# A change to a kernel

A Trainium2 kernel in raw Bass. Each change is traced through the code before it is run; then its result is given, and at the end why.

## The inputs

From the reference program:

~~~python
D_MODEL = 1024
BATCH = 1
SEQ = 256
DEPTH = 2
N_CONV_LAYERS = DEPTH // 2
N_MLA_LAYERS = DEPTH - N_CONV_LAYERS
CONV_WIDTH = 3
V_HEAD_DIM = 128
N_HEADS = D_MODEL // V_HEAD_DIM
QK_NOPE_DIM = 128
QK_ROPE_DIM = 64
KV_LORA_RANK = D_MODEL // 4
Q_LORA_RANK = 3 * D_MODEL // 8
D_FF = -(-8 * D_MODEL // (3 * 256)) * 256
ROPE_THETA = 10000.0
RMS_EPS = 1e-6
Q_BLOCK = 128
DEPTH_2 = 1
CHUNK = 64
LEFT_CHUNKS = 8
A_HEADS = 8
A_HEAD_DIM = 64
A_WIDTH = A_HEADS * A_HEAD_DIM
REL_CLIP = 128
B_HEADS = 4
B_HEAD_DIM = 128
B_WIDTH = B_HEADS * B_HEAD_DIM
CONV_K = 4
PEER_HEADS = 8
N_KEYS = 128
N_EXPERTS = N_KEYS * N_KEYS
PEER_TOPK = 16
D_KEY = 256
PEER_BLOCK = 128
EPS = 1e-6
IN_SIZES = [A_WIDTH, A_WIDTH, A_WIDTH, 2 * B_WIDTH, B_WIDTH, B_WIDTH, B_HEADS, B_HEADS, D_MODEL, D_MODEL]
IN_COLS = sum(IN_SIZES)
_drawn_inputs = setup_inputs
def setup_inputs(seed=0):
    out = dict(first_inputs(seed))
    for name, value in second_inputs(seed + 1).items():
        if name != "x":
            out[name + "_2"] = value
    return out
def setup_inputs(seed=0):
    import zlib
    import numpy as np
    out = dict(_drawn_inputs(seed))
    spreads = {}
    factors = {'conv_ffn_norm_g': 5.12,
     'kv_norm_g': 8.0,
     'kv_latent_norm_g': 8.0,
     'mla_norm_g': 8.0,
     'mla_q_norm_g': 8.0,
     'mla_ffn_norm_g': 5.635,
     'b_ada_2': 3.042,
     'norm1_g_2': 8.0,
     'conv_b_2': 200.0,
     'b_igate_2': 64.0,
     'rel_bias_2': 8.0,
     'mlstm_norm_g_2': 29.341,
     'norm2_g_2': 21.28,
     'final_g_2': 21.281}
    for name, (base, spread) in spreads.items():
        noise = np.random.default_rng([zlib.crc32(name.encode()), seed]).standard_normal(out[name].shape)
        drawn = base * np.exp(spread * noise) if base else spread * noise
        out[name] = __import__('jax').numpy.asarray(drawn.astype(out[name].dtype))
    for name, factor in factors.items():
        out[name] = (out[name] * factor).astype(out[name].dtype)
    return out
~~~

## The kernel

This version passes the check below. Parts that the changes do not touch are left out, as marked.

~~~python
from contextlib import ExitStack
import numpy as np
import concourse.bass as bass
from concourse import mybir
ALU = mybir.AluOpType
ACT = mybir.ActivationFunctionType
F32 = mybir.dt.float32
F32R = mybir.dt.float32r
U32 = mybir.dt.uint32
I32 = mybir.dt.int32
AX = mybir.AxisListType.X
P = 128
T = 256
TB = T // P
D = 1024
DC = D // P
FF = 2816
FT = FF // P
HEADS = 8
NOPE, ROPE = 128, 64
# ... lines 21 to 35 left out
RING = 3
LEAD = 2
STAGES = [("conv_in", 3 * DC), ("conv_out", DC), ("ffn1", 3 * FT), ("latent", 7), ("uq", 6), ("ukv", 4),
          ("attn_out", DC), ("ffn2", 3 * FT), ("proj", 45), ("branch", DC), ("mix_out", DC),
          ("peer_q", 2 * PH), ("peer", 2 * NK)]
FIRST = {}
BLOCKS = 0
# ... lines 43 to 48 stand in the diff
GAIN = {}
GAINS = 0
for _name, _count in [("conv", DC), ("ffn1", DC), ("kv", DC), ("mla", DC), ("kvlat", KC), ("qlat", QC), ("ffn2", DC),
                      ("final", DC), ("norm1", DC), ("norm2", DC), ("final2", DC), ("mlstm", BH), ("c", DC),
                      ("b_ada", 6 * DC), ("conv_w", CW * DC), ("conv2_w", CK * 2 * BH), ("conv2_b", 2 * BH),
                      ("inv_freq", 1)]:
    GAIN[_name] = GAINS
    GAINS += _count
def block_no(const, trip=None, per_trip=1):
    return (const, trip, per_trip)
def number(block):
    const, trip, per_trip = block
    return const if trip is None else const + trip * (RING * per_trip)
def lap(block):
    const, trip, per_trip = block
    return const // RING if trip is None else const // RING + trip * per_trip
def after(block, k):
    return (block[0] + k,) + block[1:]
def wait(eng, sem, value):
    if isinstance(value, int) and value <= 0:
        return
    eng.wait_ge(sem, value)
# ... lines 71 to 77 left out
for _name, _count in [("ident", P), ("iota", P), ("ones", P), ("mask", 3 * P), ("upto", P), ("past0", P + 1),
# ... lines 79 to 81 left out
def build(nc, stream, ada, gains, consts, positions, x_in, band_bias, gate_bias, sub_keys, out, put_off):
    with ExitStack() as ctx:
        place = [(nc.sbuf_base + 63) // 64 * 64]
        def sem(name):
            return ctx.enter_context(nc.semaphore(name))
        def sb(name, shape, dt=F32):
            t = nc.alloc_sbuf_tensor_at(name, shape, dt, offset=place[0])
            place[0] += (int(np.prod(shape[1:])) * 4 + 31) // 32 * 32
            assert place[0] <= nc.sbuf_usable_end, (name, place[0])
            return t
# ... lines 92 to 97 left out
        gv = sb("gv", [P, GAINS])
        mod = sb("mod", [P, 6 * DC])
# ... lines 100 to 103 left out
        csilu = sb("csilu", [P, DC])
# ... lines 105 to 117 left out
        place[0] = max(arena, peer_at + 8 * P * 4 * 2)
        gates = sb("gates", [P, T, NK])
        place[0] = arena
        yh = sb("yh", [P, DC, T], F32R)
        yl = sb("yl", [P, DC, T], F32R)
# ... lines 123 to 129 stand in the diff
        pr = sb("pr", [P, 2, T])
        pt = sb("pt", [P, 2, 3 * P])
        stat = sb("stat", [P, 4, 2 * AH])
        place[0] = shared
# ... lines 134 to 146 left out
        qn = sb("qn", [P, HEADS, T])
        qpe = sb("qpe", [P, 2, 2, T])
        kn = sb("kn", [P, HEADS, T])
        vm = sb("vm", [P, TB, HEADS, NOPE])
# ... lines 151 to 190 left out
        wk = ctx.enter_context(nc.psum_tensor("wk", [P, 4, 512], F32))
# ... lines 192 to 203 left out
        summed = sem("summed")
        rooted = sem("rooted")
# ... lines 206 to 227 left out
        turned = sem("turned")
        pt_ready = sem("pt_ready")
        mixed = sem("mixed")
        mixed_hi = sem("mixed_hi")
# ... lines 232 to 238 stand in the diff
        mod_ready = sem("mod_ready")
        proj_dve = sem("proj_dve")
        proj_act = sem("proj_act")
        sigmoids = sem("sigmoids")
# ... lines 243 to 285 left out
        def const(name):
            a, b = CONST[name]
            return cst[:, a:b]
        def gain(name, k=0):
            return gv[:, GAIN[name] + k:GAIN[name] + k + 1]
# ... lines 291 to 296 left out
        added = {name: i * DC for i, name in enumerate(["conv_out", "ffn1", "attn_out", "ffn2", "mix_out", "peer"])}
        def attention_base(kind):
            return 0 if kind == "latent" else HEADS
# ... lines 300 to 302 left out
        def _(sp):
            for half in range(2):
                sp.dma_start(h[:, half * 4:half * 4 + 4], x_in[:, half * 4:half * 4 + 4]).then_inc(x_landed[half], 16)
            for n in range(RING):
                sp.dma_start(raw[:, n], stream[n]).then_inc(raw_in[n], 16)
            with sp.Fori(1, BLOCKS // RING) as i:
# ... lines 309 to 314 left out
                sp.dma_start(raw[:, n % RING], stream[n]).then_inc(raw_in[n % RING], 16)
            sp.wait_ge(scaled, scaled_before("final2") + DC)
            sp.dma_start(out, sq[:]).then_inc(out_sent, 16)
            sp.wait_ge(out_sent, 16)
# ... lines 319 to 349 stand in the diff
            p0 = FIRST["peer"]
            pool.wait_ge(lo_ready, p0 + LEAD)
            with pool.Fori(0, EARLY // RING) as t:
                for k in range(RING):
# ... lines 354 to 359 left out
            with pool.Fori(0, EARLY // RING - 1) as t:
# ... lines 361 to 365 left out
        def _(pe):
# ... lines 367 to 374 left out
            def features(blk, bank, ah, al, first_wait=None):
                ready(blk)
                for c in range(DC):
                    if first_wait is not None:
                        pe.wait_ge(normed, first_wait + c + 1)
                    mm = three(wk[:, bank, 0:T], piece(wh, blk, c * P, c * P + P), piece(wl, blk, c * P, c * P + P),
                               ah[:, c], al[:, c], c == 0, c == DC - 1)
                mm.then_inc(block_used, 1)
            def tokens(blk, bank, ah, al, n, first_wait=None):
                ready(blk)
                for c in range(DC):
                    if first_wait is not None:
                        pe.wait_ge(normed, first_wait + c + 1)
                    for b in range(TB):
                        mm = three(wk[:, bank, b * P:b * P + n], ah[:, c, b * P:(b + 1) * P], al[:, c, b * P:(b + 1) * P],
                                   piece(wh, blk, c * P, c * P + n), piece(wl, blk, c * P, c * P + n),
                                   c == 0 and b == 0, c == DC - 1, skip=True)
                mm.then_inc(block_used, 1)
# ... lines 393 to 400 stand in the diff
                if c == n - 1:
                    mm.then_inc(summed, 1)
            def norm_sums(name, first=0):
                for c in range(first, NORMS[NORM_NO[name]][1]):
# ... lines 405 to 407 left out
            def conv_tile(c, blk, first):
                wait(pe, gate_copied, c)
                features(blk, 0, xh, xl, normed_before("conv") if first else None)
                wait(pe, gated, c)
                features(after(blk, 1), 1, xh, xl)
                wait(pe, conved, c)
                features(after(blk, 2), 2, xh, xl)
            conv_tile(0, block_no(0), True)
            with pe.Fori(1, DC) as c:
                conv_tile(c, block_no(0, c), False)
            def add_out(stage, ah, al, done, count, norm):
                for c in range(DC):
                    blk = block_no(FIRST[stage] + c)
                    if c == 0:
                        pe.wait_ge(done, count)
                    wait(pe, res_add, added[stage] + c - 2 if c >= RING else 0)
                    features(blk, blk[0] % RING, ah, al)
                    if c >= 2:
# ... lines 426 to 431 stand in the diff
                def w2(blk, j, start, stop):
                    ready(blk)
                    pe.wait_ge(hid_lo, base + j + 1)
                    for o in range(DC):
                        mm = three(acc_tile(o), piece(wh, blk, o * P, o * P + P), piece(wl, blk, o * P, o * P + P),
                                   hidh[:], hidl[:], start and o % 2 == 0, stop, skip=True)
                    mm.then_inc(block_used, 1)
                b0 = first % RING
                features(block_no(first), b0, xh, xl, normed_before(norm))
                features(block_no(first + 1), (b0 + 1) % RING, xh, xl)
                def triple(j, blk, start):
                    pe.wait_ge(silu_ready, base + j)
                    features(blk, b0, xh, xl)
                    pe.wait_ge(hid_ready, base + j)
                    features(after(blk, 1), (b0 + 1) % RING, xh, xl)
                    w2(after(blk, 2), j - 1, start, False)
                triple(1, block_no(first + 2), True)
                with pe.Fori(2, FT) as j:
                    triple(j, block_no(first - 1, j), False)
                w2(block_no(first + 3 * FT - 1), FT - 1, False, True)
            ffn("ffn1", "ffn1", 0)
            norm_sums("mla")
            base = normed_before("mla")
            for k in range(7):
                blk = block_no(FIRST["latent"] + k)
                wait(pe, lat_read, k - 2)
# ... lines 458 to 467 left out
            for k in range(6):
                blk = block_no(FIRST["uq"] + k)
                wait(pe, uq_read, k - 2)
                ready(blk)
                for t in range(2):
                    for c in range(QC):
                        at = (t * QC + c) * P
                        mm = three(wk[:, k % RING, t * T:(t + 1) * T], piece(wh, blk, at, at + P), piece(wl, blk, at, at + P),
# ... lines 476 to 481 left out
            for k in range(4):
                blk = block_no(FIRST["ukv"] + k)
                wait(pe, ukv_read, k - 1)
                ready(blk)
                b = 2 * (k % 2)
                if k < 2:
                    for t in range(4):
                        for c in range(KC):
                            at = c * 512 + t * P
                            mm = three(wk[:, b + t // 2, (t % 2) * T:(t % 2 + 1) * T], piece(wh, blk, at, at + P),
                                       piece(wl, blk, at, at + P), lath[:, c], latl[:, c], c == 0, c == KC - 1)
                else:
                    for t in range(TB):
                        for c in range(KC):
                            mm = three(wk[:, b + t], lath[:, c, t * P:(t + 1) * P], latl[:, c, t * P:(t + 1) * P],
# ... lines 497 to 503 stand in the diff
                        pe.wait_ge(masked, TB * (h0 + i))
                        r = AHD * (i % 2)
                        for b in range(TB):
                            mm = pe.matmul(wk[:, 3, b * P:b * P + (b + 1) * P], qa[r:r + AHD, i // 2, b * P:(b + 1) * P],
# ... lines 508 to 510 left out
                    for b in range(TB):
                        n = (b + 1) * P
                        unit = TB * (h0 + i) + b
                        wait(pe, masked, unit - 2)
                        bank = wk[:, unit % 3, 0:n]
# ... lines 516 to 521 left out
                def turn(i):
                    n = h0 + i
                    wait(pe, pt_ready, n - 1)
                    for b in range(TB):
                        pe.wait_ge(probs, TB * n + b + 1)
                        for k in range(b + 1):
                            at = (b + k) * P
                            mm = pe.transpose(acc[:, n % 2, at:at + P], pr[:, b, k * P:(k + 1) * P], const("ident"))
                    mm.then_inc(turned, 1)
                def mix(i):
                    n = h0 + i
                    pe.wait_ge(pt_ready, n + 1)
                    if kind == "latent":
                        wait(pe, mixed_lo, i - 1)
# ... lines 536 to 539 left out
                    else:
                        r = AHD * (i % 2)
                        bank = 2 + (i // 2) % 2
                        wait(pe, mixed_lo, HEADS + i // 2 - 1 if i >= 4 else 0)
# ... lines 544 to 549 left out
                for i in range(HEADS):
                    if kind == "band":
                        beside(i, 0)
                    if i + 1 < HEADS:
                        scores(i + 1)
# ... lines 555 to 578 stand in the diff
            def proj(k):
                blk = block_no(FIRST["proj"] + k)
                bank = blk[0] % RING
                if k == 0:
                    tokens(blk, bank, xh, xl, 2 * BH, base)
                elif 9 <= k < 17:
# ... lines 585 to 590 left out
                    for b in range(TB):
                        for c in range(2):
                            mm = three(wk[:, b], xh[:, 2 * s + c, b * P:(b + 1) * P], xl[:, 2 * s + c, b * P:(b + 1) * P],
# ... lines 594 to 607 left out
            def m_scores(unit):
                i, b = divmod(unit, TB)
                n = (b + 1) * P
                pe.wait_ge(decays, i + 1)
                if b == 0:
                    pe.matmul(acc[:, 0, 0:P + 1], const("upto"), rr[:, 0, 0:P + 1], start=True, stop=True)
                else:
                    pe.matmul(acc[:, 0, 0:T + 1], const("upto"), rr[:, 1], start=True, stop=False, skip_group_check=True)
                    pe.matmul(acc[:, 0, 0:P + 1], const("ones"), rr[:, 0, 0:P + 1], start=False, stop=True,
# ... lines 617 to 620 left out
            for unit in range(TB * BH):
                i, b = divmod(unit, TB)
                proj(13 + 2 * unit)
                pe.wait_ge(weighted, unit + 1)
                for k in range(b + 1):
                    mm = pe.transpose(acc[:, 2, k * P:(k + 1) * P], sv[:, k * P:(k + 1) * P], const("ident"))
# ... lines 627 to 633 left out
                wait(pe, m_out, unit)
# ... lines 635 to 639 left out
            for i in range(BH):
                wait(pe, m_gated, i - 1)
                for b in range(TB):
                    mm = pe.transpose(acc[:, i % 2, b * P:(b + 1) * P], hb[:, b, i], const("ident"))
                mm.then_inc(m_turned, 1)
            pe.wait_ge(m_gated, BH)
            def two_more(i, half):
                if 30 + 2 * i + half < 45:
                    proj(30 + 2 * i + half)
            attention("band", two_more)
            pe.wait_ge(mixed_lo, HEADS + AH // 2)
            pe.wait_ge(m_lo, BH)
            pe.wait_ge(proj_act, 30)
            for k in range(DC):
                blk = block_no(FIRST["branch"] + k)
                ready(blk)
                wait(pe, branch_sum, k - 1)
                for s in range(2):
                    for c in range(4):
                        at = (4 * s + c) * P
                        mm = three(wk[:, 2 * (k % 2) + s, 0:T], piece(wh, blk, at, at + P), piece(wl, blk, at, at + P),
                                   yh[:, 4 * s + c], yl[:, 4 * s + c], c == 0, c == 3)
                mm.then_inc(block_used, 1)
            add_out("mix_out", xh, xl, branch_lo, DC, "peer")
            base = normed_before("peer")
            for k in range(2 * PH):
                blk = block_no(FIRST["peer_q"] + k)
                wait(pe, qp_ready, k - 2)
# ... lines 668 to 670 left out
            for n in range(4 * TB):
                b, g = divmod(n, 4)
                wait(pe, key_read, n - 3)
# ... lines 674 to 677 left out
            p0 = FIRST["peer"]
# ... lines 679 to 684 left out
            with pe.Fori(1, EARLY_CHOICE // RING - 1) as t:
                for k in range(RING):
                    early(t * RING + k, k, block_no(p0 + k, t))
            for i in range(EARLY_CHOICE - RING, EARLY_CHOICE):
                if i == EARLY_CHOICE - 1:
                    pe.wait_ge(keys_ready, TB)
                    pe.wait_ge(key_read, 4 * TB)
                    for b in range(TB):
                        for s in range(3):
                            mm = pe.transpose(acc[:, b, s * P:(s + 1) * P], key[:, b, s].rearrange("p h k -> p (h k)"),
                                              const("ident"))
# ... lines 696 to 748 left out
        def _(sc_e):
            def hi(blk):
                n = number(blk)
                sc_e.wait_ge(raw_in[blk[0] % RING], (lap(blk) + 1) * 16)
                wait(sc_e, block_used, n - (RING - 1))
# ... lines 754 to 760 left out
            def square(name, c, src, src_sem=None, src_base=0):
                if c == 0:
                    wait(sc_e, normed, normed_before(name))
# ... lines 764 to 766 left out
            def norm(name, src, src_sem=None, src_base=0, splits=(), first=0):
                n = NORMS[NORM_NO[name]][1]
                sc0 = scaled_before(name)
                nc.scalar.preload_act_table(ACT.Sqrt)
                for c in range(first, n):
                    square(name, c, src, src_sem, src_base)
                sc_e.wait_ge(summed, NORM_NO[name] + 1)
                nc.scalar.activation(sd[:], wk[:, 3, 0:T], ACT.Sqrt, bias=cols[:, 0:1], scale=1.0 / (n * P)
                                     ).then_inc(rooted, 1)
                for s, (dst, off, b) in enumerate(splits):
                    for c in range(n):
                        sc_e.wait_ge(scaled, sc0 + s * n + c + 1)
                        if b is None:
                            ins = nc.scalar.activation(dst[:, off + c], sq[:, c], ACT.Copy)
                        else:
                            ins = nc.scalar.activation(dst[:, off + c], sq[:, c], ACT.Identity,
                                                       bias=mod[:, b * DC + c:b * DC + c + 1])
                        ins.then_inc(normed_hi, 1)
            sc_e.dma_start(gv[:], gains).then_inc(const_in, 16)
# ... lines 786 to 795 left out
            nc.scalar.activation(csilu[:], gv[:, GAIN["c"]:GAIN["c"] + DC], ACT.Silu).then_inc(csilu_ready, 1)
# ... lines 797 to 799 left out
            def conv_tile(c, blk):
                ahead(blk)
                used(blk)
                wait(sc_e, gated, c)
                nc.scalar.activation(gc[:], wk[:, 0, 0:T], ACT.Copy).then_inc(gate_copied, 1)
# ... lines 805 to 807 left out
                dst = yh[:, c] if isinstance(c, int) else yh[:, bass.ds(c, 1)].rearrange("p a t -> p (a t)")
                nc.scalar.activation(dst, cv[:, 2], ACT.Copy).then_inc(conved_hi, 1)
# ... lines 810 to 812 left out
            def add_out(stage, norm_name):
                for c in range(DC):
                    ahead(block_no(FIRST[stage] + c))
                    if c >= 1:
                        square(norm_name, c - 1, h, res_add, added[stage])
            add_out("conv_out", "ffn1")
            def ffn(stage, norm_name, turn, res):
                first = FIRST[stage]
                base = turn * FT
                b0 = first % RING
                norm(norm_name, h, res_add, res, splits=[(xh, 0, None)], first=DC - 1)
                def silu(blk, j):
                    used(blk)
                    wait(sc_e, hid_ready, base + j)
                    nc.scalar.activation(sg[:], wk[:, b0, 0:T], ACT.Silu).then_inc(silu_ready, 1)
                def split_hid(j, used_before):
                    sc_e.wait_ge(hid_ready, base + j + 1)
                    sc_e.wait_ge(block_used, used_before)
                    nc.scalar.activation(hidh[:], hid[:], ACT.Copy).then_inc(hid_hi, 1)
                ahead(block_no(first))
                silu(block_no(first), 0)
                ahead(block_no(first + 1))
                def triple(j, blk):
                    ahead(blk)
                    split_hid(j - 1, number(blk))
                    silu(blk, j)
                    ahead(after(blk, 1))
                    ahead(after(blk, 2))
                triple(1, block_no(first + 2))
                with sc_e.Fori(2, FT) as j:
                    triple(j, block_no(first - 1, j))
                last = block_no(first + 3 * FT - 1)
                split_hid(FT - 1, number(last))
                ahead(last)
# ... lines 847 to 857 left out
            def attention(kind, beside=None):
                h0 = attention_base(kind)
                def exps(i):
                    for b in range(TB):
                        sc_e.wait_ge(masked, TB * (h0 + i) + b + 1)
                        wait(sc_e, turned, h0 + i)
                        nc.scalar.activation(pr[:, b, 0:(b + 1) * P], sc[:, b, 0:(b + 1) * P], ACT.Exp,
                                             bias=stat[:, 0, TB * i + b:TB * i + b + 1],
                                             accum_out=stat[:, 1, TB * i + b:TB * i + b + 1]).then_inc(expd, 1)
                def keep_hi(j):
                    if kind == "latent":
                        sc_e.wait_ge(mixed, j + 1)
                        nc.scalar.activation(yh[:, j], acc[:, 2 + j % 2, 0:T], ACT.Copy).then_inc(mixed_hi, 1)
                    elif j % 2 == 1:
                        sc_e.wait_ge(mixed, h0 + j + 1)
                        nc.scalar.activation(yh[:, j // 2], acc[:, 2 + (j // 2) % 2, 0:T], ACT.Copy).then_inc(mixed_hi, 1)
                exps(0)
                for i in range(HEADS):
                    if beside:
                        beside(i, 0)
                    n = h0 + i
                    sc_e.wait_ge(turned, n + 1)
                    wait(sc_e, mixed, n - 1)
                    nc.scalar.activation(pt[:, n % 2], acc[:, n % 2, 0:3 * P], ACT.Copy).then_inc(pt_ready, 1)
                    if i + 1 < HEADS:
                        exps(i + 1)
                    if beside:
                        beside(i, 1)
                    if i >= 1:
                        keep_hi(i - 1)
                keep_hi(HEADS - 1)
# ... lines 889 to 893 left out
            def proj(k):
# ... lines 895 to 903 left out
                if k in (12, 16):
                    dst = vb[:].rearrange("p b h d -> p b (h d)") if k == 12 else va[:].rearrange("p b h d -> p b (h d)")
                    nc.scalar.activation(dst, wk[:, 0:2], ACT.Copy).then_inc(proj_act, 1)
                elif k < 25:
                    dst = qa[:, k - 17] if k < 21 else ka[:, k - 21]
                    nc.scalar.activation(dst, src, ACT.Copy).then_inc(proj_act, 1)
                else:
                    dst = ob[:, k - 25] if k < 29 else (ga if k < 37 else gb)[:, (k - 29) % DC]
                    nc.scalar.activation(dst, src, ACT.Tanh, scale=0.5).then_inc(proj_act, 1)
                    sc_e.wait_ge(proj_act, k - 14)
                    nc.scalar.activation(dst, dst, ACT.Copy, scale=0.5, bias=0.5).then_inc(sigmoids, 1)
# ... lines 915 to 929 left out
            for unit in range(TB * BH):
# ... lines 931 to 934 left out
                wait(sc_e, m_mixed, unit)
# ... lines 936 to 955 left out
            for k in range(2 * PH):
# ... lines 957 to 959 left out
                nc.scalar.activation(qp[:, k], wk[:, blk[0] % RING, 0:T], ACT.Copy).then_inc(qp_ready, 1)
# ... lines 961 to 966 left out
            def activate(blk, i, k):
                used(blk)
                nc.scalar.activation(acts[:, k], wk[:, k, 0:T], ACT.Gelu_apprx_tanh).then_inc(act_ready, 1)
# ... lines 970 to 1028 left out
            def later(blk, i, k):
# ... lines 1030 to 1032 left out
                nc.scalar.activation(acts[:, k], wk[:, k, 0:T], ACT.Gelu_apprx_tanh).then_inc(act_ready, 1)
# ... lines 1034 to 1042 left out
            with sc_e.Fori(0, (NK - 2 - EARLY) // RING - 1) as t:
# ... lines 1044 to 1049 left out
            norm("final2", h, res_add, 5 * DC)
        @block.vector
        def _(dve):
            v = nc.vector
            done = [0]
            def chain(ins):
                done[0] += 1
                ins.then_inc(step, 1)
                dve.wait_ge(step, done[0])
# ... lines 1059 to 1068 left out
            def norm(name, src, splits=(), dst=None):
                n = NORMS[NORM_NO[name]][1]
                sc0, hi0 = scaled_before(name), normed_before(name)
                dve.wait_ge(rooted, NORM_NO[name] + 1)
                wait(dve, scaled, sc0)
                wait(dve, normed, hi0)
                chain(v.reciprocal(rs[:], sd[:]))
                def scale(g, c, to):
                    v.scalar_tensor_tensor(out=to, in0=src[:, c], scalar=g(c), in1=rs[:], op0=ALU.mult,
                                           op1=ALU.mult).then_inc(scaled, 1)
                if dst is not None:
                    for c in range(n):
                        scale(dst[0], c, dst[1][:, c])
                    return
                for s, (g, th, tl, off, shift) in enumerate(splits):
                    def rest(c):
                        dve.wait_ge(normed_hi, hi0 + s * n + c + 1)
                        a, b = sq[:, c], th[:, off + c].bitcast(F32)
                        if shift is None:
                            ins = v.tensor_tensor(tl[:, off + c], a, b, ALU.subtract)
                        else:
                            ins = v.scalar_tensor_tensor(out=tl[:, off + c], in0=a, in1=b, op0=ALU.add, op1=ALU.subtract,
                                                         scalar=mod[:, shift * DC + c:shift * DC + c + 1])
                        ins.then_inc(normed, 1)
                    for c in range(n):
                        if s > 0:
                            dve.wait_ge(normed, hi0 + (s - 1) * n + c + 1)
                        scale(g, c, sq[:, c])
                        if c >= 1:
                            rest(c - 1)
                    rest(n - 1)
            def gain_of(name):
                return lambda c: gain(name, c)
# ... lines 1102 to 1112 left out
            norm("conv", h, splits=[(gain_of("conv"), xh, xl, 0, None)])
            chain(v.tensor_copy(ang[:, 0], pos_i[:]))
            chain(v.tensor_scalar(ang[:, 1], ang[:, 0], gain("inv_freq"), None, ALU.mult))
            chain(v.tensor_scalar(ang[:, 2], ang[:, 1], float(1 / (2 * np.pi)), ROUND, ALU.mult, ALU.add))
            chain(v.tensor_scalar(ang[:, 2], ang[:, 2], -ROUND, None, ALU.add))
            for k, part in enumerate(TWO_PI_PARTS):
                chain(v.scalar_tensor_tensor(out=ang[:, 1], in0=ang[:, 2], scalar=-part, in1=ang[:, 1],
                                             op0=ALU.mult, op1=ALU.add))
# ... lines 1121 to 1123 left out
            def conv_tile(c, blk):
# ... lines 1125 to 1127 left out
                w0 = GAIN["conv_w"]
                taps = gv[:, w0:w0 + CW * DC]
# ... lines 1130 to 1133 left out
                wait(dve, conv_step, c * CW)
                wait(dve, conved_lo, c)
                v.tensor_tensor(z[:, CW - 1:], gc[:], wk[:, 1, 0:T], ALU.mult).then_inc(gated, 1)
# ... lines 1137 to 1140 left out
                v.scalar_tensor_tensor(out=cv[:, 1], in0=z[:, 1:T + 1], scalar=at(taps, 1, CW), in1=cv[:, 0],
                                       op0=ALU.mult, op1=ALU.add).then_inc(conv_step, 1)
                dve.wait_ge(conv_step, c * CW + 2)
                v.scalar_tensor_tensor(out=cv[:, 0], in0=z[:, 2:T + 2], scalar=at(taps, 2, CW), in1=cv[:, 1],
                                       op0=ALU.mult, op1=ALU.add).then_inc(conv_step, 1)
# ... lines 1146 to 1148 left out
                v.tensor_tensor(cv[:, 2], cv[:, 0], wk[:, 2, 0:T], ALU.mult).then_inc(conved, 1)
                dve.wait_ge(conved_hi, c + 1)
                tile = (lambda t: t[:, c]) if isinstance(c, int) else \
                    (lambda t: t[:, bass.ds(c, 1)].rearrange("p a t -> p (a t)"))
                v.tensor_tensor(tile(yl), cv[:, 2], tile(yh).bitcast(F32), ALU.subtract).then_inc(conved_lo, 1)
# ... lines 1154 to 1163 stand in the diff
                        ins = v.tensor_tensor(h[:, c], h[:, c], src, ALU.add)
                    else:
                        ins = v.scalar_tensor_tensor(out=h[:, c], in0=src, scalar=factor(c), in1=h[:, c], op0=ALU.mult,
# ... lines 1167 to 1173 stand in the diff
                norm(norm_name, h, splits=[(gain_of(norm_name), xh, xl, 0, None)])
                def product(blk, j):
                    used(blk)
                    dve.wait_ge(silu_ready, base + j + 1)
                    wait(dve, hid_lo, base + j)
                    v.tensor_tensor(hid[:], sg[:], wk[:, (b0 + 1) % RING, 0:T], ALU.mult).then_inc(hid_ready, 1)
                def rest(j):
                    dve.wait_ge(hid_hi, base + j + 1)
                    v.tensor_tensor(hidl[:], hid[:], hidh[:].bitcast(F32), ALU.subtract).then_inc(hid_lo, 1)
                ahead(block_no(first))
                ahead(block_no(first + 1))
                product(block_no(first + 1), 0)
                def triple(j, blk):
                    ahead(blk)
                    rest(j - 1)
# ... lines 1189 to 1204 stand in the diff
                blk = block_no(FIRST["latent"] + k)
                ahead(blk)
                used(blk)
                b = blk[0] % RING
                if k < 2:
                    v.tensor_copy(lat[:, k], wk[:, b, 0:T]).then_inc(lat_read, 1)
                elif k == 3:
                    x1, x2 = wk[:, (b - 1) % RING, 0:T], wk[:, b, 0:T]
# ... lines 1213 to 1219 left out
                    v.tensor_tensor(kpe[:, 1], rt[:, 1, T:2 * T], rt[:, 0, T:2 * T], ALU.add).then_inc(lat_read, 1)
                elif k > 3:
                    v.tensor_copy(lat[:, KC + k - 4], wk[:, b, 0:T]).then_inc(lat_read, 1)
            norm("qlat", lat[:, KC:], splits=[(gain_of("qlat"), lath, latl, KC, None)])
            for k in range(6):
                blk = block_no(FIRST["uq"] + k)
                ahead(blk)
                if k == 0:
                    norm("kvlat", lat, splits=[(gain_of("kvlat"), lath, latl, 0, None)])
                used(blk)
                b = k % RING
                if k < 4:
                    v.tensor_copy(qn[:, 2 * k:2 * k + 2], wk[:, b].rearrange("p (a t) -> p a t", a=2)).then_inc(uq_read, 1)
                elif k == 5:
                    x1 = wk[:, (b - 1) % RING].rearrange("p (a t) -> p a t", a=2)
                    x2 = wk[:, b].rearrange("p (a t) -> p a t", a=2)
                    dve.wait_ge(lat_read, 7)
                    for s in range(2):
# ... lines 1238 to 1245 left out
                        ins = v.tensor_tensor(qpe[:, 1, s], rt[:, 1, T:2 * T], rt[:, 0, T:2 * T], ALU.add)
                        chain(ins)
                    v.engine_nop().then_inc(uq_read, 2)
            for k in range(4):
                blk = block_no(FIRST["ukv"] + k)
# ... lines 1251 to 1253 left out
                if k < 2:
                    v.tensor_copy(kn[:, 4 * k:4 * k + 4].rearrange("p a t -> p (a t)"),
                                  wk[:, b:b + 2].rearrange("p a t -> p (a t)")).then_inc(ukv_read, 1)
                else:
                    a = 4 * (k - 2)
                    v.tensor_copy(vm[:, :, a:a + 4].rearrange("p b a d -> p b (a d)"), wk[:, b:b + 2]).then_inc(ukv_read, 1)
            v.engine_nop().then_inc(trig, 1)
            def attention(kind, beside=None):
                h0 = attention_base(kind)
                def mask(i, b):
# ... lines 1264 to 1266 left out
                    wait(dve, expd, unit - 1)
                    if kind == "latent":
                        m, scale, src = const("mask")[:, b * P:b * P + n], MLA_SCALE, wk[:, unit % 3, 0:n]
                    else:
                        m, scale, src = bias[:, i, b * P:b * P + n], AHD ** -0.5, wk[:, 3, b * P:b * P + n]
                    chain(v.scalar_tensor_tensor(out=sc[:, b, 0:n], in0=src, scalar=scale, in1=m,
                                                 op0=ALU.mult, op1=ALU.add))
# ... lines 1274 to 1287 left out
                for i in range(HEADS + 1):
                    if beside and i < HEADS:
                        beside(i, 0)
                    if i + 1 < HEADS:
                        softmax(i + 1)
                    if beside and i < HEADS:
                        beside(i, 1)
                    if i >= 1:
                        j = i - 1
                        if kind == "latent":
                            dve.wait_ge(mixed_hi, j + 1)
                            v.tensor_tensor(yl[:, j], acc[:, 2 + j % 2, 0:T], yh[:, j].bitcast(F32), ALU.subtract
                                            ).then_inc(mixed_lo, 1)
                        elif j % 2 == 1:
# ... lines 1302 to 1318 stand in the diff
                blk = block_no(FIRST["proj"] + k)
                ahead(blk)
                if k == 0:
                    dve.wait_ge(band_in, 48)
                    used(blk)
                    for b in range(TB):
                        ins = v.tensor_tensor(gt[:, b], wk[:, blk[0] % RING, b * P:b * P + 2 * BH], gbias[:], ALU.add)
# ... lines 1326 to 1329 left out
                elif k < 9:
                    used(blk)
                    c = k - 1
                    w0 = GAIN["conv2_w"] + CK * c
                    wait(dve, conv2, k - 1)
                    v.tensor_copy(u[:, CK - 1:], wk[:, blk[0] % RING, 0:T]).then_inc(proj_dve, 1)
                    dve.wait_ge(proj_dve, k + 1)
                    chain(v.tensor_scalar(uc[:, 0], u[:, 0:T], gv[:, w0:w0 + 1], gain("conv2_b", c), ALU.mult, ALU.add))
                    for t in range(1, CK):
                        if t == CK - 1:
                            wait(dve, silu2, k - 1)
                        ins = v.scalar_tensor_tensor(out=uc[:, t], in0=u[:, t:t + T], scalar=gv[:, w0 + t:w0 + t + 1],
                                                     in1=uc[:, t - 1], op0=ALU.mult, op1=ALU.add)
# ... lines 1343 to 1356 left out
            ident, past = const("ident"), (const("past0"), const("past1"))
            chain(v.memset(rr[:], 0.0))
            def m_decays(i):
                wait(dve, decay_sums, TB * i)
                for b in range(TB):
                    n = (b + 1) * P
                    chain(v.tensor_scalar(rr[:, b, 0:n + 1], past[b], gt[:, b, BH + i:BH + i + 1], None, ALU.mult))
                    ins = v.scalar_tensor_tensor(out=rr[:, b, b * P + 1:n + 1], in0=ident, scalar=gt[:, b, i:i + 1],
                                                 in1=rr[:, b, b * P + 1:n + 1], op0=ALU.mult, op1=ALU.add)
# ... lines 1366 to 1369 left out
            def m_weigh(unit):
# ... lines 1371 to 1376 left out
                chain(v.tensor_tensor(dm[:, 1:n + 1], acc[:, 0, 1:n + 1], const("mask")[:, b * P:b * P + n], ALU.add))
# ... lines 1378 to 1389 left out
            for unit in range(TB * BH):
                i, b = divmod(unit, TB)
# ... lines 1392 to 1409 left out
            for i in range(BH):
                dve.wait_ge(m_turned, i + 1)
                wait(dve, m_lo, i - 1)
                wait(dve, m_hi, i - 1)
# ... lines 1414 to 1417 left out
            attention("band", lambda i, half: proj(30 + 2 * i + half) if 30 + 2 * i + half < 45 else None)
            dve.wait_ge(sigmoids, 20)
            for k in range(DC):
                blk = block_no(FIRST["branch"] + k)
# ... lines 1422 to 1424 left out
                v.tensor_tensor(uc[:, 0], ga[:, k], wk[:, b, 0:T], ALU.mult).then_inc(step, 1)
                done[0] += 1
                chain(v.tensor_tensor(uc[:, 1], gb[:, k], wk[:, b + 1, 0:T], ALU.mult))
                wait(dve, branch_lo, k)
                v.tensor_tensor(uc[:, 2], uc[:, 0], uc[:, 1], ALU.add).then_inc(branch_sum, 1)
                dve.wait_ge(branch_hi, k + 1)
                v.tensor_tensor(xl[:, k], uc[:, 2], xh[:, k].bitcast(F32), ALU.subtract).then_inc(branch_lo, 1)
            add_out("mix_out", columns(mod, 2 * DC))
            norm("peer", h, splits=[(columns(modg[:, 1]), xh, xl, 0, 3)])
# ... lines 1434 to 1499 left out
            def weigh(i, k, key_1):
                wait(dve, w_hi, i)
                wait(dve, w_lo, i)
# ... lines 1503 to 1550 left out
            for c in range(DC):
                v.scalar_tensor_tensor(out=h[:, c], in0=acc_tile(c), scalar=mod[:, 5 * DC + c:5 * DC + c + 1], in1=h[:, c],
                                       op0=ALU.mult, op1=ALU.add).then_inc(res_add, 1)
# ... lines 1554 to 1559 left out
def kernel(x, positions, conv_norm_g, conv_w_in, conv_w, conv_w_out, conv_ffn_norm_g, conv_ffn_w13, conv_ffn_w2,
# ... lines 1561 to 1571 left out
    def ffn(w13, w2):
        gu = pieces(f(w13)[0]).reshape(2, FT, P, 1024)
        o = f(w2)[0].reshape(FT, P, D)
        order = [gu[0, 0], gu[1, 0]]
        for j in range(1, FT):
            order += [gu[0, j], gu[1, j], o[j - 1]]
        return np.stack(order + [o[FT - 1]])
    blocks.append(ffn(conv_ffn_w13, conv_ffn_w2))
    dkv = f(w_dkv)
    half = ROPE // 2
# ... lines 1582 to 1646 left out
~~~

## The check

Each version is built for the chip and then run in the instruction-level simulator with its race detector on. The run must end, and the outputs must be finite and agree with the reference within bounds. A version can fail by a data race, a semaphore race, a deadlock, NaN or inf, wrong values, a read of memory that it has not written, or a refusal by the build. The simulator fills memory that was never written with NaN and refuses most reads of bytes that still belong to an earlier tile.

## Change 1, to the kernel above

~~~diff
--- before.py
+++ after.py
@@ -43,6 +43,7 @@
 for _name, _count in STAGES:
     FIRST[_name] = BLOCKS
     BLOCKS += _count
+MOD_BANK = (FIRST["ffn2"] + 2) % RING
 NORMS = [("conv", DC, 1), ("ffn1", DC, 1), ("mla", DC, 2), ("qlat", QC, 1), ("kvlat", KC, 1), ("ffn2", DC, 1),
          ("final", DC, 0), ("mix", DC, 1), ("peer", DC, 1), ("final2", DC, 0)]
 NORM_NO = {n: i for i, (n, _, _) in enumerate(NORMS)}
@@ -123,7 +124,6 @@
         sq = sb("sq", [P, DC, T])
         ada_acc = sb("ada_acc", [P, 6, D])
         ada_w = sb("ada_w", [P, 2, D])
-        ada_p = sb("ada_p", [P, D])
         shared = place[0]
         place[0] = arena + 2 * 8192
         sc = sb("sc", [P, 2, T])
@@ -232,7 +232,6 @@
         mixed_lo = sem("mixed_lo")
         ada_in = [sem("ada_in0"), sem("ada_in1")]
         csilu_ready = sem("csilu_ready")
-        ada_scaled = sem("ada_scaled")
         ada_added = sem("ada_added")
         ada_done = sem("ada_done")
         mod_summed = sem("mod_summed")
@@ -319,31 +318,11 @@
         @block.gpsimd
         def _(pool):
             pool.wait_ge(csilu_ready, 1)
-            def load(n):
-                part, k = divmod(n, DC)
-                pool.dma_start(ada_w[:, n % 2], ada[k * P:(k + 1) * P, part * D:(part + 1) * D]).then_inc(ada_in[n % 2], 16)
-            def load_next(n):
-                if n + 2 < 6 * DC:
-                    load(n + 2)
-            load(0)
-            load(1)
             for n in range(6 * DC):
                 part, k = divmod(n, DC)
-                pool.wait_ge(ada_in[n % 2], (n // 2 + 1) * 16)
-                if k == 0:
-                    pool.tensor_scalar(ada_acc[:, part], ada_w[:, n % 2], csilu[:, k:k + 1], None, ALU.mult
-                                       ).then_inc(ada_scaled, 1)
-                    pool.wait_ge(ada_scaled, n + 1)
-                    load_next(n)
-                else:
-                    wait(pool, ada_added, part * (DC - 1) + k - 1)
-                    pool.tensor_scalar(ada_p[:], ada_w[:, n % 2], csilu[:, k:k + 1], None, ALU.mult
-                                       ).then_inc(ada_scaled, 1)
-                    pool.wait_ge(ada_scaled, n + 1)
-                    load_next(n)
-                    pool.tensor_tensor(ada_acc[:, part], ada_acc[:, part], ada_p[:], ALU.add).then_inc(ada_added, 1)
-            pool.wait_ge(ada_added, 6 * (DC - 1))
-            pool.wait_ge(mod_summed, 1)
+                wait(pool, ada_added, n - 1)
+                pool.dma_start(ada_w[:, n % 2], ada[k * P:(k + 1) * P, part * D:(part + 1) * D]).then_inc(ada_in[n % 2], 16)
+            pool.wait_ge(mod_summed, 6)
             pool.dma_start(bias[:], band_bias).then_inc(band_in, 16)
             pool.dma_start(sk[:], sub_keys).then_inc(band_in, 16)
             pool.dma_start(gbias[:], gate_bias).then_inc(band_in, 16)
@@ -393,8 +372,6 @@
             def norm_sum(name, c):
                 if c == 0:
                     wait(pe, rooted, NORM_NO[name])
-                    if name == "ffn2":
-                        pe.wait_ge(mod_ready, 1)
                 pe.wait_ge(squares, squares_before(name) + c + 1)
                 n = NORMS[NORM_NO[name]][1]
                 mm = pe.matmul(wk[:, 3, 0:T], const("ones"), sq[:, c], start=c == 0, stop=c == n - 1)
@@ -426,6 +403,12 @@
                         norm_sum(norm, c - 2)
                 norm_sums(norm, DC - 2)
             add_out("conv_out", yh, yl, conved_lo, DC, "ffn1")
+            def mod_sums(part):
+                pe.wait_ge(ada_added, (part + 1) * DC)
+                for j in range(part * DC, (part + 1) * DC):
+                    mm = pe.matmul(wk[:, MOD_BANK, j:j + 1], ada_acc[:, part, (j % DC) * P:(j % DC + 1) * P],
+                                   const("ones")[:, 0:1], start=True, stop=True)
+                mm.then_inc(mod_summed, 1)
             def ffn(stage, norm, turn):
                 first = FIRST[stage]
                 base = turn * FT
@@ -497,7 +480,7 @@
                                        piece(wh, blk, c * 512, c * 512 + 512), piece(wl, blk, c * 512, c * 512 + 512),
                                        c == 0, c == KC - 1)
                 mm.then_inc(block_used, 1)
-            def attention(kind, beside):
+            def attention(kind, beside=None):
                 h0 = attention_base(kind)
                 def scores(i):
                     if kind == "band":
@@ -555,24 +538,19 @@
                     turn(i)
                     if kind == "band":
                         beside(i, 1)
-                    else:
-                        beside(i)
                     if i >= 1:
                         mix(i - 1)
                 mix(HEADS - 1)
             pe.wait_ge(ukv_read, 4)
             pe.wait_ge(trig, 3)
-            pe.wait_ge(ada_added, 6 * (DC - 1))
-            def mod_sums(i):
-                for j in range(6 * i, 6 * i + 6):
-                    mm = pe.matmul(wk[:, 3, j:j + 1], ada_acc[:, j // DC, (j % DC) * P:(j % DC + 1) * P],
-                                   const("ones")[:, 0:1], start=True, stop=True)
-                if i == HEADS - 1:
-                    mm.then_inc(mod_summed, 1)
-            attention("latent", mod_sums)
+            attention("latent")
             add_out("attn_out", yh, yl, mixed_lo, HEADS, "ffn2")
+            for part in range(4):
+                mod_sums(part)
             ffn("ffn2", "ffn2", 1)
             norm_sums("final")
+            for part in range(4, 6):
+                mod_sums(part)
             norm_sums("mix")
             pe.wait_ge(mod_ready, 1)
             base = normed_before("mix")
@@ -1154,10 +1132,22 @@
             conv_tile(0, block_no(0))
             with dve.Fori(1, DC) as c:
                 conv_tile(c, block_no(0, c))
-            def add_out(stage, factor=None):
+            def ada_piece(n):
+                part, k = divmod(n, DC)
+                dve.wait_ge(ada_in[n % 2], (n // 2 + 1) * 16)
+                if k == 0:
+                    v.tensor_scalar(ada_acc[:, part], ada_w[:, n % 2], csilu[:, k:k + 1], None, ALU.mult
+                                    ).then_inc(ada_added, 1)
+                else:
+                    dve.wait_ge(ada_added, n)
+                    v.scalar_tensor_tensor(out=ada_acc[:, part], in0=ada_w[:, n % 2], scalar=csilu[:, k:k + 1],
+                                           in1=ada_acc[:, part], op0=ALU.mult, op1=ALU.add).then_inc(ada_added, 1)
+            def add_out(stage, factor=None, beside=None):
                 for c in range(DC):
                     blk = block_no(FIRST[stage] + c)
                     ahead(blk)
+                    if beside:
+                        beside(c)
                     used(blk)
                     src = wk[:, blk[0] % RING, 0:T]
                     if factor is None:
@@ -1167,7 +1157,7 @@
                                                      op1=ALU.add)
                     ins.then_inc(res_add, 1)
             add_out("conv_out")
-            def ffn(stage, norm_name, turn):
+            def ffn(stage, norm_name, turn, pieces_of):
                 first = FIRST[stage]
                 base = turn * FT
                 b0 = first % RING
@@ -1189,16 +1179,18 @@
                     ahead(after(blk, 1))
                     product(after(blk, 1), j)
                     ahead(after(blk, 2))
-                triple(1, block_no(first + 2))
-                with dve.Fori(2, FT) as j:
-                    triple(j, block_no(first - 1, j))
+                for j in range(1, FT):
+                    triple(j, block_no(first + 3 * j - 1))
+                    if j <= len(pieces_of):
+                        ada_piece(pieces_of[j - 1])
                 last = block_no(first + 3 * FT - 1)
                 rest(FT - 1)
                 ahead(last)
                 used(last)
                 for c in range(DC):
                     v.tensor_tensor(h[:, c], h[:, c], acc_tile(c), ALU.add).then_inc(res_add, 1)
-            ffn("ffn1", "ffn1", 0)
+            dve.wait_ge(csilu_ready, 1)
+            ffn("ffn1", "ffn1", 0, range(0, 21))
             norm("mla", h, splits=[(gain_of("kv"), xh, xl, 0, None), (gain_of("mla"), yh, yl, 0, None)])
             dve.wait_ge(trig, 2)
             for k in range(7):
@@ -1302,17 +1294,23 @@
                             dve.wait_ge(mixed_hi, HEADS + j // 2 + 1)
                             v.tensor_tensor(yl[:, j // 2], acc[:, 2 + (j // 2) % 2, 0:T], yh[:, j // 2].bitcast(F32),
                                             ALU.subtract).then_inc(mixed_lo, 1)
-            attention("latent")
-            dve.wait_ge(mod_summed, 1)
-            chain(v.tensor_tensor(mod[:], wk[:, 3, 0:6 * DC], gv[:, GAIN["b_ada"]:GAIN["b_ada"] + 6 * DC], ALU.add))
+            def piece_of_head(i, half):
+                if half == 1:
+                    ada_piece(21 + i)
+            attention("latent", piece_of_head)
+            def piece_of_block(c):
+                if c in (1, 3, 5):
+                    ada_piece(29 + c // 2)
+            add_out("attn_out", beside=piece_of_block)
+            ffn("ffn2", "ffn2", 1, range(32, 6 * DC))
+            norm("final", h, dst=(gain_of("final"), h))
+            dve.wait_ge(mod_summed, 6)
+            chain(v.tensor_tensor(mod[:], wk[:, MOD_BANK, 0:6 * DC], gv[:, GAIN["b_ada"]:GAIN["b_ada"] + 6 * DC], ALU.add))
             for s, name in enumerate(["norm1", "norm2"]):
                 part = mod[:, (3 * s + 1) * DC:(3 * s + 2) * DC]
                 chain(v.scalar_tensor_tensor(out=modg[:, s], in0=part, scalar=1.0,
                                              in1=gv[:, GAIN[name]:GAIN[name] + DC], op0=ALU.add, op1=ALU.mult))
             v.engine_nop().then_inc(mod_ready, 1)
-            add_out("attn_out")
-            ffn("ffn2", "ffn2", 1)
-            norm("final", h, dst=(gain_of("final"), h))
             chain(v.memset(u[:, 0:CK - 1], 0.0))
             norm("mix", h, splits=[(columns(modg[:, 0]), xh, xl, 0, 0)])
             def proj(k):
~~~

### Trace

1. Hunks in order.
- `MOD_BANK = (FIRST["ffn2"] + 2) % RING`: new PSUM bank number in `wk`.
- `ada_p` and the semaphore `ada_scaled` are removed.
- GpSimd: only DMAs into `ada_w[:, n % 2]` remain, gated by `ada_added`; the `bias`, `sk`, `gbias` loads wait for `mod_summed` 6.
- PE `norm_sum`: the `mod_ready` wait for "ffn2" is removed.
- PE `mod_sums(part)`: 8 matmuls into `wk[:, MOD_BANK, j:j + 1]`, one increment per part.
- PE `attention`: no `beside` for "latent"; parts 0-3 come after `add_out("attn_out")`, parts 4-5 after `norm_sums("final")`.
- DVE: `ada_piece` writes `ada_acc`; `ffn` is unrolled; pieces are spread over four places; the `mod` block moves behind `norm("final")`.

2. Bank number. `FIRST`: conv_in 0, conv_out 24, ffn1 32, latent 98, uq 105, ukv 111, attn_out 115, ffn2 123. So `b0 = 123 % 3 = 0`, ffn2 uses banks 0 and 1 plus `acc_tile`, and `MOD_BANK = 125 % 3 = 2`.

3. Piece count. ffn1 runs j = 1..21 and issues pieces 0..20. Attention calls `beside(i, 1)` for i = 0..7: pieces 21..28. `piece_of_block` at c = 1, 3, 5 gives 29, 30, 31. ffn2 has `range(32, 48)`, j = 1..16: pieces 32..47. All 48 appear once, in order. The unrolled block number `first + 3j - 1` equals the old `first - 1 + j * 3`; slot and lap agree, because the constant only gains multiples of 3.

4. `ada_w` ring. Load n waits for `ada_added >= n - 1`, meaning pieces 0..n-2 are complete; piece n-2 is the last reader of slot n % 2. n = 0, 1: no wait. n = 2: value 1, piece 0 done. n = 47: value 46, piece 45 done. Each slot has its own semaphore with one DMA in flight; piece n waits for `(n // 2 + 1) * 16`: 16, 16, 32, up to 384. One engine increments `ada_added`. For k > 0, `dve.wait_ge(ada_added, n)` orders the read of `ada_acc[:, part]` behind piece n-1. `csilu` is covered by the new `dve.wait_ge(csilu_ready, 1)`. All operands are fp32 SBUF on 128 partitions with a `[P, 1]` scalar, legal on DVE.

5. Can the sums deadlock? PE `mod_sums(3)` needs `ada_added >= 32`. DVE issues piece 31 at c = 5 of `add_out("attn_out")`, behind earlier PE blocks and load 31. Part 5 needs 48, reached at j = 16 of ffn2. After `csilu_ready`, loads depend only on earlier pieces. DVE's `mod_summed >= 6` follows `norm("final")`, whose sums PE issues before parts 4-5. No cycle forms here.

6. Is bank 2 free for parts 0-3? `add_out("attn_out")` uses bank `(115 + c) % 3`: c = 1, 4, 7 land on bank 2 (block 122 for c = 7). DVE reads it in `h[:, 7] + src`, raising `res_add` to 24. PE ends `add_out` with `norm_sums(norm, DC - 2)`, waiting on `squares` for c = 6, 7. Square 7 is issued in ScalarE's `norm(..., first=DC - 1)` with `src_sem=res_add`; its wait line is left out, but it reads `h[:, 7]`, which that same DVE instruction writes. The chain `res_add` → `squares` → PE therefore puts the DVE read of bank 2 ahead of `mod_sums(0)`.

7. Do the 48 columns survive? ffn2 writes banks 0, 1 and `acc_tile`; the norm sums write bank 3. The definition of `acc_tile` is left out. Each mod matmul has `start=True`; the Trainium skill, "PSUM — Partial Sum Buffer", states that this clears status bits and not data, so earlier columns keep their values. DVE reads all 48 after `mod_summed >= 6`. PE's `proj` blocks start at 189 and reach bank 2 only behind `pe.wait_ge(mod_ready, 1)`, as at the old read.

8. Removed `mod_ready` wait for "ffn2". It guarded bank 3 while `mod` was read from it; `mod` has left bank 3. Of the other bank 3 readers, ScalarE's sqrt is covered by `wait(pe, rooted, ...)` and DVE's ukv copies by `pe.wait_ge(ukv_read, 4)`.

9. Readers of `mod` on ScalarE. `norm("mix")` uses `bias=mod[...]` after `scaled`, which DVE raises after the chained write of `mod`. The `chain` wait precedes those scales, which orders them.

10. Aliases of `ada_acc` and `ada_w`. Layout from `arena`: `yh` 8192, `yl` 8192, `sq` 8192, `ada_acc` 24576 (24576..49152), `ada_w` 8192 (49152..57344); `shared` falls from 61440 to 57344. Then `place[0] = arena + 2 * 8192` puts `sc` 2048, `pr` 2048, `pt` 3072, `stat` 256 at 16384..23808, inside `sq`. These miss the ada buffers. Tensors placed from `shared` shift down 4096 together.

11. Lifetimes grow. Before, `ada_acc` was dead after latent attention; now `ada_w` is written until mid ffn2 and `ada_acc` is read until after `norm_sums("final")`. The placements in lines 151-190 are left out. The old order `pool.wait_ge(mod_summed, 1)` before the `bias`, `sk`, `gbias` loads suggests those tensors overlay the ada area; the new wait for 6 covers every PE read and, through `ada_added >= 48`, every DVE access. The other second-half tensors are written after `mod` is formed, since DVE's `memset(u...)` follows the `mod_summed` wait and PE's `proj` follows `mod_ready`.

12. Later band loads. `mod_summed` reaches 6 before "mix"; DVE waits `band_in >= 48` in `proj(0)`, the full count of three DMAs. GpSimd's later peer work starts behind `lo_ready`, far afterwards. If those tensors overlay first-half buffers instead, a later load is only safer.

13. Neighbours on DVE. Pieces touch only `ada_acc`, `ada_w`, `csilu`. For k = 0 the write goes to a part not written before, and at n = 8 no wait on piece 7 is needed, as the bytes differ. Increments of `ada_added` come from one strict FIFO queue. PE's waits at 8, 16, ..., 48 name whole parts. In attention the old `dve.wait_ge(mod_summed, 1)` before `add_out` is gone; it ordered only the `mod` read, and `add_out` keeps `used(blk)`.

14. Is `mod` needed earlier? Its printed readers are the `modg` lines, "mix", `add_out("mix_out")`, "peer" and the final peer add; "ffn2" and "final" use `shift=None`. All follow the write. The summation order in `ada_acc` is unchanged, in fp32.

15. Weighing. No fault follows from the printed lines. The riskiest new access is the `mod_sums(0)` write into bank 2 after DVE's read of block 122; it is closed by `pe.wait_ge(squares, ...)` for c = 7 through `res_add`. The residual risks are unseen overlays of the ada area and the size of the unrolled DVE stream. The version is expected to pass.

Verdict before the run: it passes the check (chance of passing: 77 in 100).

### Result

The version passed the check. It also gave the right result on a Trainium2 chip.

## Why change 1 passed

A near version failed with a data race:

~~~text
PsumBankConflict: PSUM bank conflict (core 0): Activation READ(wk) and the earlier PE WRITE(wk) both use PSUM bank 3, partitions 0-31, and nothing orders them: the earlier instruction is PE instruction #3027 and engine Activation is only synchronized with PE instructions through #3017.
Prior Instruction I-1805 :  PE Matmult out=[dt.float32@wk_set+1801:[[2048, 128], [1, 1]]] in=[dt.float32@cst_58_set+256:[[1282, 128], [1, 1]], dt.float32@ada_acc_73_set+1152:[[6144, 128], [1, 128]]] start_tensor_calc=True stop_tensor_calc=True tile_size=(128, 128) tile_position=(0, 0) 
[cut]
~~~

From that version to this one:

~~~diff
--- before.py
+++ after.py
@@ -44,4 +44,5 @@
     FIRST[_name] = BLOCKS
     BLOCKS += _count
+MOD_BANK = (FIRST["ffn2"] + 2) % RING
 NORMS = [("conv", DC, 1), ("ffn1", DC, 1), ("mla", DC, 2), ("qlat", QC, 1), ("kvlat", KC, 1), ("ffn2", DC, 1),
          ("final", DC, 0), ("mix", DC, 1), ("peer", DC, 1), ("final2", DC, 0)]
@@ -406,5 +407,5 @@
                 pe.wait_ge(ada_added, (part + 1) * DC)
                 for j in range(part * DC, (part + 1) * DC):
-                    mm = pe.matmul(wk[:, 3, T + j:T + j + 1], ada_acc[:, part, (j % DC) * P:(j % DC + 1) * P],
+                    mm = pe.matmul(wk[:, MOD_BANK, j:j + 1], ada_acc[:, part, (j % DC) * P:(j % DC + 1) * P],
                                    const("ones")[:, 0:1], start=True, stop=True)
                 mm.then_inc(mod_summed, 1)
@@ -1305,5 +1306,5 @@
             norm("final", h, dst=(gain_of("final"), h))
             dve.wait_ge(mod_summed, 6)
-            chain(v.tensor_tensor(mod[:], wk[:, 3, T:T + 6 * DC], gv[:, GAIN["b_ada"]:GAIN["b_ada"] + 6 * DC], ALU.add))
+            chain(v.tensor_tensor(mod[:], wk[:, MOD_BANK, 0:6 * DC], gv[:, GAIN["b_ada"]:GAIN["b_ada"] + 6 * DC], ALU.add))
             for s, name in enumerate(["norm1", "norm2"]):
                 part = mod[:, (3 * s + 1) * DC:(3 * s + 2) * DC]
~~~

The choice of PSUM bank for the 48 mod columns decides the case. The Trainium skill, "PSUM — Partial Sum Buffer", states that two engines on one bank and quadrant collide even at disjoint columns.

The near version wrote `wk[:, 3, T + j:T + j + 1]`, beside the norm sums in `wk[:, 3, 0:T]`. PE issues `mod_sums` straight after the norm sums, and ScalarE's `ACT.Sqrt` read of bank 3 waits only for `summed`. The message names PE write I-1805 at `wk_set+1801` = 3·512 + 256 + 9, so j = 9, part 1, behind the "ffn2" sums. Its distance #3027 − #3017 = 10 fits that matmul being the tenth after the last sum. The message is cut before it prints the Activation reader; that Sqrt is the only printed ScalarE read of bank 3. Before the change, `mod_sums` wrote bank 3 during latent attention, away from any Sqrt, and `pe.wait_ge(mod_ready, 1)` held the "ffn2" sums back.

`MOD_BANK = (123 + 2) % 3 = 2` avoids this. The ffn2 `features` use banks 0 and 1, and the norms use bank 3. The last printed reader of bank 2, DVE's add of block 122, likely precedes `mod_sums(0)` through `res_add` and `squares`. DVE reads `mod` after `dve.wait_ge(mod_summed, 6)`, and `proj` starts behind `pe.wait_ge(mod_ready, 1)`.

The trace in hindsight. One detail is false: step 14 says "final" uses `shift=None`, but that norm takes the `dst` path, which has no shift; it reads no `mod` either way, so the conclusion stands. Steps 2, 6 and 7 decided it: bank 2, clear of ffn2's banks 0 and 1 and of the norm bank 3, with block 122's read ordered first. The trace never traced `mod_sums` running beside ScalarE's Sqrt, which is the overlap that the bank choice makes harmless. Step 6 rested on the left-out wait in `square`, step 7 on the left-out `acc_tile`, and step 11 on a guess about overlays of `ada_acc` and `ada_w`. The pass settles these three for the checker, and the build settles the size of the unrolled DVE stream.

To carry over. When a change moves matmul outputs to another point in the PE stream, list every other engine's access to the target PSUM bank and quadrant that may be in flight then, and require an order, such as a semaphore chain, for each. Free columns in a bank that another engine is reading do not avoid the collision.
